# A change to a kernel

A Trainium2 kernel in Tile. Each change is traced through the code before it is run; then its result is given, and at the end why.

## The inputs

From the reference program:

~~~python
D_MODEL = 1024
BATCH = 1
SEQ = 256
DEPTH = 1
GRID_W = 64
CTX_LEN = 256
ATT_HEADS = 8
ATT_KV_HEADS = 2
ATT_GROUP = ATT_HEADS // ATT_KV_HEADS
ATT_HEAD_DIM = 64
ATT_WIDTH = ATT_HEADS * ATT_HEAD_DIM
ATT_KV_WIDTH = ATT_KV_HEADS * ATT_HEAD_DIM
WINDOW = 128
BLOCK = 128
ROPE_BASE = 10000.0
HG_WIDTH = D_MODEL // 2
HG_EXPAND = 128
HG_HEADS = HG_WIDTH // HG_EXPAND
CHUNK = 64
D_FF = 2816
N_MOD = 9
IN_WIDTH = ATT_WIDTH + 2 * ATT_KV_WIDTH + 5 * HG_WIDTH + 2 * D_MODEL
EPS = 1e-6
NEG_INF = -1e30
DEPTH_2 = 2
Q_BLOCK = 128
NEG_INF_2 = -1e30
LN_EPS = 1e-5
RMS_EPS = 1e-6
MLA_HEADS = 4
MLA_Q_RANK = 256
MLA_KV_RANK = 128
MLA_NOPE = 64
MLA_ROPE = 32
MLA_V = 64
ROPE_THETA = 10000.0
SB_HEADS = 4
SB_DIM = 64
SW_Q_HEADS = 8
SW_KV_HEADS = 2
SW_DIM = 64
SW_WINDOW = 128
DF_HEADS = 4
DF_DIM = 32
DF_VDIM = 2 * DF_DIM
A_WIDTH = MLA_HEADS * MLA_V
B_WIDTH = SB_HEADS * SB_DIM
C_WIDTH = SW_Q_HEADS * SW_DIM
D_WIDTH = DF_HEADS * DF_VDIM
N_BRANCH = 4
N_EXPERTS = 32
TOP_K = 2
def setup_inputs(seed=0):
    out = dict(first_inputs(seed))
    for name, value in second_inputs(seed + 1).items():
        if name != "x":
            out[name + "_2"] = value
    return out
def setup_inputs(seed=0):
    import zlib
    import numpy as np
    out = dict(_drawn_inputs(seed))
    spreads = {}
    factors = {'norm_pre': 3.391,
     'norm_post': 3.667,
     'attn_sink': 8.0,
     'hgrn_lb_fwd': 4.74,
     'hgrn_lb_bwd': 3.657,
     'hgrn_norm': 4.477,
     'mla_q_norm_2': 8.0,
     'mla_kv_norm_2': 8.0,
     'sw_sinks_2': 7.076,
     'df_lq1_2': 5.989,
     'df_lk1_2': 4.456,
     'df_lq2_2': 8.0,
     'df_lk2_2': 8.0,
     'df_subln_2': 8.0,
     'b_gate_2': 8.0,
     'ln1_b_2': 2.895,
     'ln2_b_2': 3.519}
    for name, (base, spread) in spreads.items():
        noise = np.random.default_rng([zlib.crc32(name.encode()), seed]).standard_normal(out[name].shape)
        drawn = base * np.exp(spread * noise) if base else spread * noise
        out[name] = __import__('jax').numpy.asarray(drawn.astype(out[name].dtype))
    for name, factor in factors.items():
        out[name] = (out[name] * factor).astype(out[name].dtype)
    return out
~~~

## The kernel

This version passes the check below. Parts that the changes do not touch are left out, as marked.

~~~python
import math
from collections import deque
from contextlib import ExitStack
import numpy as np
import concourse.bass as bass
import concourse.tile as tile
from concourse import mybir
FT = mybir.dt.float32
FR = mybir.dt.float32r
I32 = mybir.dt.int32
AF = mybir.ActivationFunctionType
OP = mybir.AluOpType
AX = mybir.AxisListType
PSUM = bass.MemoryType.PSUM
D = 1024
DT = 8
S = 256
FF = 2816
FT_N = 22
CAP = 32
# ... lines 21 to 27 stand in the diff
        self.nc = nc
        self.seq = []
        self.free = {"raw": deque(), "split": deque()}
        self.loaded = self.ready = self.taken = 0
        self.raw, self.parts, self.held, self.out = {}, {}, {}, []
        self.names = 0
        self.end = {}
    def add(self, ap, split=True, end=None):
        self.add_units([ap[i] for i in range(ap.shape[0])], split, end)
    def add_units(self, aps, split=True, end=None):
        self.seq += [(a, split) for a in aps]
        if end:
            self.end[end] = len(self.seq)
    def slots(self, kind, pool, n, until=None, **tag):
        for _ in range(n):
            self.free[kind].append((pool, f"{kind}{self.names}", self.end[until] if until else 1 << 30, tag))
            self.names += 1
# ... lines 45 to 52 left out
        kind, slot = self.held.pop(i)
# ... lines 54 to 65 left out
    def _prepare(self):
        nc = self.nc
        self._load()
        while self.ready < self.loaded:
            i = self.ready
            if self.seq[i][1]:
# ... lines 72 to 75 left out
                lo = slot[0].tile([128, 1024], FR, name=slot[1] + "l", **slot[3])
# ... lines 77 to 91 left out
    def more(self, out=None):
# ... lines 93 to 97 left out
def build(tc, A, out):
    nc = tc.nc
    es = ExitStack()
    V, SC, PE, GP = nc.vector, nc.scalar, nc.tensor, nc.gpsimd
    E = es.enter_context
    const = E(tc.tile_pool(name="const", bufs=1))
    psum = E(tc.tile_pool(name="psum", bufs=4, space=PSUM))
    st = Weights(nc)
    def pmm(tag="mm"):
        return psum.tile([128, 512], FT, name=tag, tag=tag, bufs=4)
# ... lines 108 to 111 left out
    def add(o, a, b):
        tt(o, a, b, OP.add)
    def copy_act(o, a):
        SC.activation(o, a, AF.Copy)
    def split(hi, lo, x):
        SC.activation(hi, x, AF.Copy)
        V.tensor_tensor(out=lo, in0=x, in1=hi, op=OP.subtract)
    def mm3(o, lh, ll, rh, rl, first, last):
        PE.matmul(o, lhsT=lh, rhs=rh, start=first, stop=False)
        PE.matmul(o, lhsT=lh, rhs=rl, start=False, stop=False)
        PE.matmul(o, lhsT=ll, rhs=rh, start=False, stop=last)
    def rsqrt(pool, v, n):
        t = pool.tile([128, n], I32, name="rs_t", bufs=2)
        y = pool.tile([128, n], FT, name="rs_y", bufs=4)
        w = pool.tile([128, n], FT, name="rs_w", bufs=2)
        V.tensor_scalar(t, v.bitcast(I32), 1, None, op0=OP.logical_shift_right)
        V.tensor_scalar(y.bitcast(I32), t, -1.0, float(0x5F3759DF), op0=OP.mult, op1=OP.add)
        for _ in range(3):
            V.scalar_tensor_tensor(w, y, -0.5, v, op0=OP.mult, op1=OP.mult)
            V.tensor_tensor(out=w, in0=w, in1=y, op=OP.mult)
            V.scalar_tensor_tensor(y, w, 1.5, y, op0=OP.add, op1=OP.mult)
        return y
# ... lines 134 to 136 left out
        V.tensor_scalar(t, v.bitcast(I32), 1, None, op0=OP.logical_shift_right)
# ... lines 138 to 145 left out
    GP.dma_start(out=cols, in_=A["cols"])
    ident = const.tile([128, 128], FT, name="ident")
    GP.dma_start(out=ident, in_=A["ident"])
    X = const.tile([128, 2, D], FT, name="X")
# ... lines 150 to 158 left out
    own = Weights(nc)
# ... lines 160 to 183 left out
    for d in range(DT):
# ... lines 185 to 188 left out
    st.add(A["w_out"], end="mixer")
    st.add(A["f2_in"])
    st.add(A["f2_out"], end="ffn2")
    for l in range(2):
        for n in ("ta", "fm_sw", "tb", "fm_df", "fm_sb", "fm_kr", "mla"):
            if n == "ta":
                st.add(A[n][l][0:2], "pool")
                st.add(A[n][l][2:])
            else:
                st.add(A[n][l])
# ... lines 199 to 208 stand in the diff
    st.slots("split", spl.enter_context(tc.tile_pool(name="splitp", bufs=1)), 2, "merge0")
    b1 = ExitStack()
    p1 = b1.enter_context(tc.tile_pool(name="p1", bufs=1))
    sel = p1.tile([128, 2], FT, name="sel")
    GP.dma_start(out=sel, in_=A["sel"])
    for i in range(2):
        SC.dma_start(out=X[:, i, :], in_=A["x"][i * 128:(i + 1) * 128, :])
    pc = ExitStack()
    pC = pc.enter_context(tc.tile_pool(name="pC", bufs=1, side="right"))
    C = pC.tile([128, 2, D], FT, name="C")
    for i in range(2):
        SC.dma_start(out=C[:, i, :], in_=A["ctx"][i * 128:(i + 1) * 128, :])
    tok = [X[:, 0, :], X[:, 1, :], C[:, 0, :], C[:, 1, :]]
    f = ExitStack()
    pf = f.enter_context(tc.tile_pool(name="pf", bufs=1))
    st.slots("raw", pf, 4, "first", tag="hid2", bufs=12)
    st.slots("split", pf, 4, "first", tag="hid2", bufs=12)
# ... lines 226 to 233 left out
    def ada_step(n, half, tag="ax"):
        if half == 0:
            ada_P[n] = pmm(tag)
        P = ada_P[n]
# ... lines 238 to 252 left out
        V.tensor_tensor(out=mod[:, 4 * n:4 * n + 4, :], in0=P2[:, 0:8].rearrange("p (a b) -> p a b", b=2),
                        in1=cols[:, OB + 4 * n:OB + 4 * n + 4, None].to_broadcast([128, 4, 2]), op=OP.add)
# ... lines 255 to 265 left out
    def bcast_rows(dst, c, scale=1.0):
# ... lines 267 to 272 left out
    def gate_rows(pool, i, r, w):
# ... lines 274 to 276 left out
        G = pool.tile([128, D], FT, name="G", bufs=1)
        bcast_rows(G, c, ROOT)
        return G
    def diagonal(pool, c):
        d = pool.tile([128, 128], FT, name="diag", bufs=3)
        SC.activation(d, ident, AF.Copy, scale=c)
        return d
# ... lines 284 to 290 left out
    def tile_T(x, emit, scale=None):
        for h in range(2):
            P = pmm("ax")
            P4 = P.rearrange("p (a b) -> p a b", a=4)
            for b in range(4):
                PE.matmul(P4[:, b, :], lhsT=x[:, 512 * h + 128 * b:512 * h + 128 * b + 128],
                          rhs=ident if scale is None else scale, start=True, stop=True)
            emit(4 * h, P4)
    def affine(o, p, g, b, act):
        if act:
            SC.activation(o, p, AF.Identity, bias=b, scale=g)
        else:
            V.tensor_scalar(o, p, g, b, op0=OP.mult, op1=OP.add)
    def affine_T(pool, x, i, dst, g, b, scale):
        sl = slice(128 * i, 128 * i + 128)
        def emit(d0, P):
            h = pool.tile([128, 4, 128], FT, name="h32t", bufs=2)
            for c in range(4):
                affine(h[:, c, :], P[:, c, :], g(d0 + c), b(d0 + c), d0 == 0)
            hi, lo = (dst[k][:, d0:d0 + 4, sl] for k in ("hi", "lo"))
# ... lines 311 to 316 left out
    def normed(pool, x, bufs=2):
        ss = pool.tile([128, 1], FT, name="ss", bufs=4)
        y = pool.tile([128, D], FT, name="xn", bufs=bufs)
        SC.activation(y, x, AF.Square, accum_out=ss)
        V.tensor_scalar(ss, ss, D * 1e-6, None, op0=OP.add)
        r = rsqrt1(pool, ss)
        V.tensor_scalar(y, x, r, None, op0=OP.mult)
# ... lines 324 to 335 left out
                GP.tensor_scalar(dst["hi"][:, d, :], h, 1.0, None, op0=OP.mult)
            else:
                V.tensor_copy(dst["hi"][:, d, :], h)
            V.tensor_tensor(out=dst["lo"][:, d, :], in0=h, in1=dst["hi"][:, d, :], op=OP.subtract)
        transposed_rows(ys, emit)
    class Post:
        def __init__(self, pool, x, G, y=None):
            self.pool, self.x, self.G = pool, x, G
            self.y = pool.tile([128, D], FT, name="py", bufs=2) if y is None else y
            self.sum_to = y is not None
            self.ss = pool.tile([128, 2], FT, name="pss", bufs=4)
        def half(self, h, P):
            sl = slice(512 * h, 512 * h + 512)
            y = self.y[:, sl]
            if self.sum_to:
                V.tensor_tensor(out=y, in0=P, in1=y, op=OP.add)
                P = y
            scr = self.pool.tile([128, 512], FT, name="pscr", bufs=1)
            SC.activation(scr, P, AF.Square, accum_out=self.ss[:, h:h + 1])
            (GP if self.sum_to else V).tensor_tensor(out=y, in0=P, in1=self.G[:, sl], op=OP.mult)
# ... lines 356 to 363 left out
    xT = [pf.tile([128, 2, 512], FT, name="xT", tag="Y", bufs=4) for _ in range(DT // 2)]
    ys = [normed(pf, t, 4) for t in tok]
    def rows_of(r):
        def keep(d, P):
            (copy_act if d % 2 else V.tensor_copy)(xT[d // 2][:, d % 2, 256 * r:256 * r + 256], P[:, :256])
# ... lines 369 to 381 left out
                GP.tensor_scalar(hT["hi"][:, d, :], xd, 1.0, None, op0=OP.mult)
            else:
                copy_act(hT["hi"][:, d, :], xd)
            V.tensor_tensor(out=hT["lo"][:, d, :], in0=xd, in1=hT["hi"][:, d, :], op=OP.subtract)
# ... lines 386 to 392 left out
        P = []
# ... lines 394 to 403 left out
        V.tensor_tensor(out=hd, in0=P[1][:, :n], in1=g, op=OP.mult)
# ... lines 405 to 418 left out
    P = [pmm() for _ in range(4)]
# ... lines 420 to 426 left out
    def swiglu_out(hs, ts, held=0, after=lambda u: None):
# ... lines 428 to 458 left out
    V.tensor_tensor(out=lbm, in0=lbz[:, :, 0, :], in1=lbz[:, :, 1, :], op=OP.max)
    V.tensor_tensor(out=lbe, in0=lbz, in1=lbm[:, :, None, :].to_broadcast([128, 2, 2, 4]), op=OP.subtract)
    SC.activation(lbe, lbe, AF.Exp)
    V.tensor_tensor(out=lbm, in0=lbe[:, :, 0, :], in1=lbe[:, :, 1, :], op=OP.add)
    V.reciprocal(lbm, lbm)
    V.tensor_tensor(out=lbc[:, :, 0, :], in0=lbe[:, :, 0, :], in1=lbm, op=OP.mult)
# ... lines 465 to 468 left out
        SC.dma_start(out=crow[r], in_=A["crows"][r:r + 1, :].to_broadcast([128, D]))
# ... lines 470 to 474 left out
    held = []
# ... lines 476 to 493 left out
    for j in range(2, FT_N):
        hs.append(swiglu_in(pf, hT, 512, 12))
        mod_tiles(mod_in(j))
        if j == 10:
            Y = [pf.tile([128, D], FT, name="y1", tag="Y", bufs=4) for _ in range(4)]
# ... lines 499 to 510 left out
    for r in range(2):
        ts = range(2 * r, 2 * r + 2)
        G = gate_rows(pf, 0, r, 0.5)
        posts = {t: Post(pf, tok[t], G, Y[t]) for t in ts}
        for h, t, P in swiglu_out(hs, ts, after=first_rows if r else (lambda u: mod_tiles(mod_last(u)))):
# ... lines 516 to 524 left out
    GP.dma_start(out=rows, in_=A["rows1"].to_broadcast([128, 520]))
# ... lines 526 to 530 left out
        return pt.tile(list(shape), dt, name="s2", tag="s2", bufs=7)
    t = s2()
    GP.dma_start(out=t[:, :384], in_=A["hsuf"])
    GP.tensor_scalar(Ms, t[:, :384].rearrange("p (a b) -> p a b", a=3), 1.0, None, op0=OP.mult)
    GP.tensor_scalar(ghn, ghn, 0.5, None, op0=OP.mult)
# ... lines 536 to 538 left out
        P = [pmm() for _ in ts]
# ... lines 540 to 573 left out
        V.tensor_tensor(out=qT[:, h, :], in0=p[:, :256], in1=s, op=OP.mult)
# ... lines 575 to 577 left out
    for i, P in enumerate(token_major(tiles4)):
# ... lines 579 to 584 left out
        P = pmm("ax")
# ... lines 586 to 593 left out
        V.tensor_tensor(out=kd, in0=K[i], in1=kd, op=OP.mult)
# ... lines 595 to 601 left out
        for i, P in enumerate(token_major(tiles4)):
# ... lines 603 to 623 left out
        P = pmm("ax")
# ... lines 625 to 639 left out
        P = pmm("ax")
# ... lines 641 to 652 left out
    GP.dma_start(out=rope, in_=A["rope1"])
    rperm = pt.tile([128, 128], FT, name="rperm")
    GP.dma_start(out=rperm, in_=A["rperm1"])
# ... lines 656 to 660 left out
        V.tensor_tensor(out=t, in0=P2[:, :256], in1=rope[:, 1, :], op=OP.mult)
        V.tensor_tensor(out=raw, in0=raw, in1=rope[:, 0, :], op=OP.mult)
        V.tensor_tensor(out=dst, in0=raw, in1=t, op=OP.add)
# ... lines 664 to 670 left out
    raw = s2()
# ... lines 672 to 680 left out
    pa = pc2.enter_context(tc.tile_pool(name="pa", bufs=1))
    amask = pa.tile([128, 2, 128], FT, name="amask")
    GP.dma_start(out=amask, in_=A["amask1"])
    Mh = pa.tile([128, 2, 2, 512], FR, name="Mh")
    for dr in range(2):
        for half in range(2):
# ... lines 687 to 690 left out
    GP.dma_start(out=hc_m, in_=A["hcmask"])
    ksum = pa.tile([128, 4, 256], FT, name="ksum")
    GP.tensor_tensor(out=ksum, in0=kT[:, 0], in1=kT[:, 1], op=OP.add)
# ... lines 694 to 696 left out
        P = pmm("ax")
        for k in range(4):
            PE.transpose(P[:, 128 * k:128 * k + 128], o[:, 128 * k:128 * k + 128], ident)
        sl = slice(128 * i, 128 * i + 128)
        split(dst["hi"][:, :, sl], dst["lo"][:, :, sl], P.rearrange("p (a b) -> p a b", a=4))
    def attention(i):
        nm = pa.tile([128, 8], FT, name="nmax", bufs=2)
# ... lines 704 to 729 left out
        V.tensor_tensor(out=es_, in0=sink, in1=nm, op=OP.add)
        SC.activation(es_, es_, AF.Exp)
        V.tensor_tensor(out=den, in0=den, in1=es_, op=OP.add)
        V.reciprocal(den, den)
        o = pa.tile([128, 512], FT, name="oatt", tag="pr", bufs=3)
        V.tensor_tensor(out=o.rearrange("p (h d) -> p h d", h=8), in0=PO.rearrange("p (h d) -> p h d", h=8),
                        in1=den[:, :, None].to_broadcast([128, 8, 64]), op=OP.mult)
        rows_T(oaT, i, o)
        yield
    def within(i):
# ... lines 740 to 742 left out
        for half in range(2):
# ... lines 744 to 753 left out
            for l4 in range(4):
# ... lines 755 to 772 left out
                P4 = P.rearrange("p (h t) -> p h t", h=4)
# ... lines 774 to 795 left out
    for i, P in enumerate(token_major([(hx, 0), (hx, 1)])):
        g = pR.tile([128, 512], FT, name=f"hg{i}")
        SC.activation(g, P, AF.Tanh, scale=0.5)
        V.scalar_tensor_tensor(g, g, 1.0, P, op0=OP.add, op1=OP.mult)
        GP.tensor_tensor(out=g, in0=g, in1=ghn, op=OP.mult)
# ... lines 801 to 825 left out
    GP.dma_start(out=mk, in_=A["masks2"][:, 0:2, :])
    before = pk.tile([128, 128], FT, name="before")
    GP.dma_start(out=before, in_=A["masks2"][:, 3, 256:384])
    posi = pk.tile([128, 256], I32, name="posi")
    GP.dma_start(out=posi, in_=A["positions"].to_broadcast([128, 256]))
    posqi = pk.tile([128, 2], I32, name="posqi")
    GP.dma_start(out=posqi, in_=A["positions"].rearrange("o (a p) -> p (o a)", p=128))
    g_ = ExitStack()
    pg = g_.enter_context(tc.tile_pool(name="pg", bufs=1))
    st.slots("split", pg, 2, "mixer")
    G = gate_rows(pg, 1, 0, 1.0)
    ohT, mT = ({k: pg.tile([128, n, 256], FR, name=m + k) for k in ("hi", "lo")} for m, n in (("ohT", 4), ("mT", DT)))
    for i in range(2):
        o = OP_[i]
        ss = pg.tile([128, 1], FT, name="hss", bufs=2)
        scr = pg.tile([128, 512], FT, name="pscr", bufs=1)
        SC.activation(scr, o, AF.Square, accum_out=ss)
        V.tensor_scalar(ss, ss, 1.0 / 512, 1e-6, op0=OP.mult, op1=OP.add)
        V.scalar_tensor_tensor(o, o, rsqrt1(pg, ss), HG[i], op0=OP.mult, op1=OP.mult)
# ... lines 845 to 847 left out
        GP.tensor_tensor(out=a, in0=a, in1=gd, op=OP.add)
        SC.activation(mT["hi"][:, 2 * e:2 * e + 2, :], a, AF.Copy, scale=0.5)
        V.scalar_tensor_tensor(mT["lo"][:, 2 * e:2 * e + 2, :], a, 0.5, mT["hi"][:, 2 * e:2 * e + 2, :], op0=OP.mult, op1=OP.subtract)
# ... lines 851 to 854 left out
    for i, P in enumerate(token_major([(mT, 0), (mT, 1)])):
        posts[i].half(0, P)
    for i, P in enumerate(token_tiles([(mT, 0), (mT, 1)])):
# ... lines 858 to 862 left out
    c2 = E(tc.tile_pool(name="c2", bufs=1, side="right"))
# ... lines 864 to 870 left out
    iota = c2.tile([128, 64], FT, name="iota")
# ... lines 872 to 880 left out
    def tables():
# ... lines 882 to 898 left out
        c_2 = float(np.float32(np.floor((two_pi - c_1) * 2 ** 21) / 2 ** 21))
        c_3 = two_pi - c_1 - c_2
        for i in range(2):
# ... lines 902 to 905 left out
            V.tensor_scalar(kq, kq, magic, None, op0=OP.subtract)
            V.scalar_tensor_tensor(rr, kq, -c_1, ang, op0=OP.mult, op1=OP.add)
            V.scalar_tensor_tensor(rr, kq, -c_2, rr, op0=OP.mult, op1=OP.add)
            V.scalar_tensor_tensor(rr, kq, -c_3, rr, op0=OP.mult, op1=OP.add)
            if i == 0:
                V.tensor_scalar(rr, rr, math.pi / 2, None, op0=OP.add)
            V.tensor_scalar(rr, rr, 3.1415925, -3.1415925, op0=OP.min, op1=OP.max)
# ... lines 913 to 920 stand in the diff
    class Stats:
        def __init__(self, pool, name):
            self.pool = pool
            self.sums, self.sq = (pool.tile([128, 2], FT, name=n + name) for n in ("sum", "sq"))
            self.c, self.d, self.v, self.nm = (pool.tile([128, 1], FT, name=n + name) for n in ("sc", "sd", "sv", "sm"))
        def half(self, h, x, scr):
            if h == 0:
                V.tensor_scalar(self.c, self.sums[:, 0:1], -1.0 / 512, None, op0=OP.mult)
            SC.activation(scr, x, AF.Square, bias=self.c, accum_out=self.sq[:, h:h + 1])
            if h == 0:
                V.tensor_scalar(self.sq[:, 0:1], self.sq[:, 0:1], D * 1e-5, None, op0=OP.add)
        def mean(self):
            s = self.sums
            V.tensor_scalar(self.nm, s[:, 0:1], s[:, 1:2], -1.0 / D, op0=OP.add, op1=OP.mult)
        def deviation(self):
            s, d, v = self.sums, self.d, self.v
            V.tensor_scalar(d, s[:, 1:2], s[:, 0:1], 1.0 / 32, op0=OP.subtract, op1=OP.mult)
            V.tensor_scalar(v, d, d, self.sq[:, 0:1], op0=OP.mult, op1=OP.subtract)
            V.tensor_scalar(v, v, self.sq[:, 1:2], -1.0 / D, op0=OP.subtract, op1=OP.mult)
            self.r = rsqrt1(self.pool, v)
    f = ExitStack()
    pf = f.enter_context(tc.tile_pool(name="pf2", bufs=1))
    st.slots("split", pf, 2, "ffn2")
    hs = []
    for j in range(FT_N):
        hs.append(swiglu_in(pf, hx, 256, FT_N))
        if j == 4:
            G = gate_rows(pf, 2, 0, 0.5)
            tables()
    posts = [Post(pf, tok[i], G) for i in range(2)]
    xT = x_parts("x")
    for h, i, P in swiglu_out(hs, range(2), 4):
        posts[i].half(h, P)
        if h:
            posts[i].finish()
            sl = slice(128 * i, 128 * i + 128)
            tile_T(X[:, i, :], lambda d, P: split(xT["hi"][:, d:d + 4, sl], xT["lo"][:, d:d + 4, sl], P))
# ... lines 958 to 960 left out
    U = E(tc.tile_pool(name="shared", bufs=1, side="right"))
    def unit(shape, name, dt=FT):
        return U.tile([128] + list(shape), dt, name=name, tag="u", bufs=SHARED)
    DN_ALPHA = 4.0 ** 0.25
    sw_slopes = [2.0 ** (-8.0 * (i + 1) / 8) for i in range(8)]
    df_slopes = [2.0 ** (-8.0 * (i + 1) / 4) for i in range(4)]
    for l in range(2):
        L = ExitStack()
# ... lines 969 to 978 stand in the diff
        OT = [pL.tile([128, 1280], FT, name=f"o{i}") for i in range(2)]
        at = ExitStack()
        pa = at.enter_context(tc.tile_pool(name="pa2", bufs=1))
        st.slots("split", pa, 1, f"att{l}")
        def rowin(name, shape, src):
            t = pa.tile([128] + list(shape), FT, name=name)
            GP.dma_start(out=t, in_=src)
            return t
        rw = rowin("rw", [200], A["rows2"][l:l + 1, :].to_broadcast([128, 200]))
# ... lines 988 to 993 left out
        V.tensor_reduce(lam, lsc.rearrange("p (a c) -> p a c", a=2), axis=AX.X, op=OP.add)
        SC.activation(lam, lam, AF.Exp)
# ... lines 996 to 1003 left out
        for i, P in enumerate(token_major(xt2)):
            scr = pa.tile([128, 256], FT, name="scr2", bufs=2)
# ... lines 1006 to 1027 left out
        def transposed(prs):
            PT = pmm("ax")
# ... lines 1030 to 1096 left out
        for i in range(2):
# ... lines 1098 to 1130 left out
            sq = pa.tile([128, 256], FT, name="scr2", bufs=2)
# ... lines 1132 to 1242 left out
        mo = moe_es.enter_context(tc.tile_pool(name="mo", bufs=1, side="right"))
        gb = mo.tile([128, 2, D], FT, name="gb")
        gr, br = gb[:, 0, :], gb[:, 1, :]
        at = ExitStack()
        pg = at.enter_context(tc.tile_pool(name="pg2", bufs=1))
        def small(shape, name, pool=pg):
            return pool.tile([128] + list(shape), FT, name=name)
# ... lines 1250 to 1258 left out
        g1, b1_ = lncol(l, 0), lncol(l, 1)
        g2, b2 = lncol(l, 2), lncol(l, 3)
# ... lines 1261 to 1306 left out
        def add_up(i, h, P):
            x = X[:, i, 512 * h:512 * h + 512]
            V.scalar_tensor_tensor(x, x, DN_ALPHA, P, op0=OP.mult, op1=OP.add, accum_out=rows_[i].sums[:, h:h + 1])
            scr = pg.tile([128, 512], FT, name="lscr", bufs=1)
# ... lines 1311 to 1321 left out
        def ranks(v, n, name):
            m = v.shape[1]
            gt = small([m, n, n], name + "t")
            other, own = v[:, :, None, :].to_broadcast([128, m, n, n]), v[:, :, :, None].to_broadcast([128, m, n, n])
            V.tensor_tensor(out=gt, in0=other, in1=own, op=OP.subtract)
            o = 0 if n == 4 else 16
            tri_ = lower[:, o:o + n * n].rearrange("p (a b) -> p a b", a=n)
            V.tensor_tensor(out=gt, in0=gt, in1=tri_[:, None, :, :].to_broadcast([128, m, n, n]), op=OP.is_gt)
            rk = small([m, n], name + "r")
            V.tensor_reduce(rk, gt, axis=AX.X, op=OP.add)
            return rk
        zs = small([2, 32], "z")
        def logits(i):
            rows_[i].mean()
            V.scalar_tensor_tensor(zs[:, i, :], wrs[:, 0, :], rows_[i].nm, lg[i][:, 0:32], op0=OP.mult, op1=OP.add)
            rows_[i].deviation()
            nr, r = small([1], f"nr{i}"), rows_[i].r
# ... lines 1339 to 1347 stand in the diff
            gsc = small([2, 8], "gsc")
            V.tensor_tensor(out=bias_.rearrange("p (i g) e -> p i (g e)", i=2), in0=score,
                            in1=rb[:, None, :].to_broadcast([128, 2, 32]), op=OP.add)
            rk = ranks(bias_, 4, "rk")
            V.scalar_tensor_tensor(top2, rk, 1.5, bias_, op0=OP.is_lt, op1=OP.mult)
            V.tensor_reduce(gsc.rearrange("p i g -> p (i g)"), top2, axis=AX.X, op=OP.add)
            V.tensor_scalar(rk, rk, 1.5, None, op0=OP.is_lt)
            gk = ranks(gsc, 8, "gk").rearrange("p i g -> p (i g)")
            V.scalar_tensor_tensor(selx.rearrange("p i (g e) -> p (i g) e", e=4), gk[:, :, None].to_broadcast([128, 16, 4]), 0.5,
# ... lines 1357 to 1368 stand in the diff
        for i, P in enumerate(token_tiles([(mT, 0), (mT, 1)])):
# ... lines 1370 to 1377 stand in the diff
        place = small([2, 32], "place", mo)
        V.scalar_tensor_tensor(place, PP[:, 0:64].rearrange("p (a b) -> p a b", a=2), 1.0, selx, op0=OP.add, op1=OP.mult)
        PP = pmm("ax")
        for i in range(2):
            PE.matmul(PP[:, 0:32], lhsT=cnt[:, 0, :], rhs=selx[:, i, :], start=i == 0, stop=i == 1)
        most = small([32], "most", mo)
        copy_act(most, PP[:, 0:32])
        for i in range(2):
            normed_rows(i, *nr_[i])
        at.close()
        L.close()
# ... lines 1389 to 1394 stand in the diff
        pe = r4.enter_context(tc.tile_pool(name="pe", bufs=1))
        gm, gs = small([2, 32], "gm", mo), small([2, 2], "gs", mo)
        def weights():
            V.tensor_tensor(out=gm, in0=selx, in1=score, op=OP.mult)
# ... lines 1399 to 1451 stand in the diff
            def hidden(p):
                P = quads[p]["P"]
                hs_ = pe.tile([128, 256], FT, name="ehs", bufs=2)
                SC.activation(hs_, P[:, 0:256], AF.Silu)
                V.tensor_tensor(out=hs_, in0=P[:, 256:512], in1=hs_, op=OP.mult)
                quads[p]["hs"] = hs_
            def hidden_T(p):
                PT = pmm("ax")
                for k in range(2):
                    PE.transpose(PT[:, 128 * k:128 * k + 128], quads[p]["hs"][:, 128 * k:128 * k + 128], ident)
                hT_ = pe.tile([128, 2, 128], FT, name="ehT", bufs=2)
                copy_act(hT_, PT[:, :256].rearrange("p (a b) -> p a b", a=2))
                quads[p]["hT"] = hT_
            def second(p):
                d_ = quads[p]
                d_["y"] = []
                for h in range(2):
                    P = pmm("ax")
                    ws = [w2_of(p, s, h) for s in range(4)]
                    for k in range(2):
                        for s in range(4):
                            PE.matmul(P[32 * s:32 * s + 32, :], lhsT=d_["hT"][:, k, 32 * s:32 * s + 32],
                                      rhs=ws[s](k), start=k == 0, stop=k == 1, tile_position=(0, 32 * s))
                    after()
                    yh, yl = (pe.tile([128, 512], FR, name=n, bufs=2) for n in ("yh", "yl"))
                    SC.activation(yh, P, AF.Copy, scale=d_["gsl"])
                    V.scalar_tensor_tensor(yl, P, d_["gsl"], yh, op0=OP.mult, op1=OP.subtract)
                    d_["y"].append((yh, yl))
            def combine(p):
# ... lines 1481 to 1518 stand in the diff
            return lambda k: t[:, 512 * k:512 * k + 512]
# ... lines 1520 to 1574 stand in the diff
    k, m = w.shape
    return np.ascontiguousarray(w.reshape(k // 128, 128, m // 128, 128).transpose(2, 1, 0, 3)).reshape(m // 128, 128, k)
def mov(w, n=512):
    k, m = w.shape
    w = w.reshape(k // 128, 128, m // n, n).transpose(2, 0, 1, 3).reshape(-1, 2, 128, n)
# ... lines 1580 to 1582 left out
def layout(I):
    o = {}
    o["x"] = I["x"].reshape(S, D)
    o["ctx"] = I["ctx"].reshape(S, D)
    o["ident"] = np.eye(128, dtype=np.float32)
# ... lines 1588 to 1602 left out
    at = np.cumsum([0, 512, 128, 128, 512, 512, 512, 512, 512, 1024, 1024])
# ... lines 1604 to 1628 left out
    half = 16
# ... lines 1630 to 1669 left out
    at = np.cumsum([0, 256, 128, 32, 256, 256, 256, 512, 128, 128, 256, 256, 256])
    ta, tb, fm, mla, br, gate, moe = [], [], {}, [], [], [], []
# ... lines 1672 to 1714 left out
~~~

## The check

Each version is built for the chip and then run in the instruction-level simulator with its race detector on. The run must end, and the outputs must be finite and agree with the reference within bounds. A version can fail by a data race, a semaphore race, a deadlock, NaN or inf, wrong values, a read of memory that it has not written, or a refusal by the build. The simulator fills memory that was never written with NaN and refuses most reads of bytes that still belong to an earlier tile. Tile gives a tile its slot at its first write; tiles of one tag take their slots in the order in which the code first writes them, while other ready work may be reordered; a deadlock over slots is found when the kernel is built.

## Change 1, to the kernel above

~~~diff
--- before.py
+++ after.py
@@ -21,7 +21,7 @@
 ETB = 2
 QUADS = 8
 RING3 = 10
-RING4 = 3
+RING4 = 4
 SHARED = 13
 class Weights:
     def __init__(self, nc):
@@ -199,10 +199,7 @@
         st.add(A["w_gate"][l], end=f"att{l}")
         st.add(A["w_br"][l])
         st.add(A["w_out2"][l], end=f"merge{l}")
-        order = list(range(16))
-        for p in range(QUADS):
-            order += [24 * (p + 1) + u for u in range(16) if p < QUADS - 1] + [24 * p + 16 + u for u in range(8)]
-        st.add_units([A["moe"][l, u] for u in order], False, end=f"moe{l}")
+        st.add(A["moe"][l], False, end=f"moe{l}")
     ringp = E(tc.tile_pool(name="ringp", bufs=1))
     st.slots("raw", ringp, 6)
     spl = ExitStack()
@@ -913,8 +910,16 @@
             SC.activation(cs[:, i, :], rr, AF.Sin)
         V.tensor_scalar(cs[:, 1, :], cs[:, 1, :], cols[:, OFRQ + 1:OFRQ + 2], None, op0=OP.mult)
     cosT, sinT = cs[:, 0, :], cs[:, 1, :]
+    class Halves:
+        def __init__(self, name):
+            self.t = [c2.tile([128, 4, 256], FR, name=f"{name}{h}", tag="xp", bufs=4) for h in range(2)]
+        def __getitem__(self, at):
+            p, d, t = at
+            if isinstance(d, int):
+                return self.t[d // 4][p, d % 4, t]
+            return self.t[d.start // 4][p, d.start % 4:(d.stop - 1) % 4 + 1, t]
     def x_parts(n):
-        return {k: c2.tile([128, DT, 256], FR, name=n + k, tag="x" + k) for k in ("hi", "lo")}
+        return {k: Halves(n + k) for k in ("hi", "lo")}
     def lncol(l, w):
         o = 138 + 32 * l + 8 * w
         return cols[:, o:o + 8]
@@ -969,10 +974,8 @@
         pL = L.enter_context(tc.tile_pool(name="pL", bufs=1))
         if l:
             xT = x_parts("x")
-            def keep(i):
-                sl = slice(128 * i, 128 * i + 128)
-                tile_T(X[:, i, :], lambda d, P: split(xT["hi"][:, d:d + 4, sl], xT["lo"][:, d:d + 4, sl], P))
-            second_norm(lambda i, h: None if h == 0 else keep(i))
+            with tc.tile_pool(name="pn", bufs=1) as pn:
+                norm_T(pn, xT)
             st.more()
             moe_es.close()
         xt2 = [(xT, 0), (xT, 1)]
@@ -1339,9 +1342,9 @@
             V.scalar_tensor_tensor(zs[:, i, :], zs[:, i, :], r, wrs[:, 1, :], op0=OP.mult, op1=OP.add)
             V.tensor_tensor(out=nr, in0=rows_[i].nm, in1=r, op=OP.mult)
             return nr, r
-        split_rows = []
+        sigmoid = []
         def route():
-            split_rows.append(SC.activation(zs, zs, AF.Exp, scale=-1.0))
+            sigmoid.append(SC.activation(zs, zs, AF.Exp, scale=-1.0))
             V.tensor_scalar(zs, zs, 1.0, None, op0=OP.add)
             V.reciprocal(score, zs)
             bias_, top2 = small([16, 4], "biased"), small([16, 4], "top2")
@@ -1357,12 +1360,9 @@
                                    rk, op0=OP.is_lt, op1=OP.mult)
         def normed_rows(i, nr, r):
             for h in range(2):
-                sl = slice(512 * h, 512 * h + 512)
-                x = X[:, i, sl]
-                with tc.issue_after(split_rows[0].ins) if i or h else ExitStack():
+                x = X[:, i, 512 * h:512 * h + 512]
+                with tc.issue_after(sigmoid[0].ins):
                     SC.activation(x, x, AF.Identity, bias=nr, scale=r)
-                    copy_act(xh[:, i, sl], x)
-                split_rows.append(GP.tensor_tensor(out=xl[:, i, sl], in0=x, in1=xh[:, i, sl], op=OP.subtract))
         for i, P in enumerate(token_major([(mT, 0), (mT, 1)])):
             add_up(i, 0, P)
         nr_ = []
@@ -1370,8 +1370,6 @@
             add_up(i, 1, P)
             nr_.append(logits(i))
         route()
-        xs = x_parts("s")
-        xh, xl = (xs[k].rearrange("p (i a) b -> p i (a b)", i=2) for k in ("hi", "lo"))
         PP = pmm("ax")
         PE.matmul(PP[:, 0:64], lhsT=cnt[:, 1, :], rhs=selx.rearrange("p i e -> p (i e)"), start=True, stop=False)
         PE.matmul(PP[:, 32:64], lhsT=cnt[:, 0, :], rhs=selx[:, 0, :], start=False, stop=True)
@@ -1389,6 +1387,7 @@
         spl.close()
         r4 = ExitStack()
         st.slots("raw", U, 4, f"moe{l}", tag="u", bufs=SHARED)
+        st.slots("raw", c2, 4, f"moe{l}", tag="xp", bufs=4)
         if RING4:
             st.slots("raw", r4.enter_context(tc.tile_pool(name="ring4", bufs=1)), RING4, f"moe{l}")
         st.more()
@@ -1399,53 +1398,48 @@
             V.tensor_reduce(gs[:, 0, :], gm, axis=AX.X, op=OP.add)
             V.reciprocal(gs[:, 1, :], gs[:, 0, :])
             V.tensor_tensor(out=gm, in0=gm, in1=gs[:, 1, :, None].to_broadcast([128, 2, 32]), op=OP.mult)
-        def expert_pass(place, w13_of, w2_of, after, acc):
-            groups, quads = {}, {}
-            def group(q):
-                OH = pe.tile([128, 2, 8, CAP], FR, name="OH", bufs=2)
+        def expert_pass(place, w13_of, w2_of, after, main):
+            quads = {}
+            def gather(p):
+                OH = pe.tile([128, 2, 4, CAP], FT, name="OH", bufs=2)
                 for i in range(2):
-                    V.tensor_tensor(out=OH[:, i], in0=iota[:, None, :CAP].to_broadcast([128, 8, CAP]),
-                                    in1=place[:, i, 8 * q:8 * q + 8, None].to_broadcast([128, 8, CAP]), op=OP.is_equal)
-                groups[q] = OH.rearrange("p i e s -> p i (e s)"), {}
-            def gather(q, h):
-                OH, xg = groups[q]
-                xg[h] = pe.tile([128, 4, 256], FT, name="xg", bufs=3)
-                for b in range(0, 4, 2):
+                    V.tensor_tensor(out=OH[:, i], in0=iota[:, None, :CAP].to_broadcast([128, 4, CAP]),
+                                    in1=place[:, i, 4 * p:4 * p + 4, None].to_broadcast([128, 4, CAP]), op=OP.is_equal)
+                OH = OH.rearrange("p i e s -> p i (e s)")
+                xg = pe.tile([128, DT, 128], FT, name="xg", bufs=2)
+                for h in range(2):
                     P = pmm("ax")
-                    for c in range(2):
-                        d = 4 * h + b + c
-                        n = 0
+                    for b in range(4):
+                        d = 4 * h + b
                         for i in range(2):
-                            for part in (xh, xl):
-                                PE.matmul(P[:, 256 * c:256 * c + 256], lhsT=part[:, i, 128 * d:128 * d + 128], rhs=OH[:, i, :],
-                                          start=n == 0, stop=n == 3)
-                                n += 1
-                    for c in range(2):
-                        d = 4 * h + b + c
-                        affine(xg[h][:, b + c, :], P[:, 256 * c:256 * c + 256], g1[:, d:d + 1], b1_[:, d:d + 1], b)
+                            PE.matmul(P[:, 128 * b:128 * b + 128], lhsT=X[:, i, 128 * d:128 * d + 128], rhs=OH[:, i, :],
+                                      start=i == 0, stop=i == 1)
+                    for b in range(4):
+                        d = 4 * h + b
+                        affine(xg[:, d, :], P[:, 128 * b:128 * b + 128], g1[:, d:d + 1], b1_[:, d:d + 1], h)
+                return OH, xg
             def prepare(p):
-                OH = groups[p // 2][0][:, :, 128 * (p % 2):128 * (p % 2) + 128]
+                OH, xg = gather(p)
                 PT = pmm("ax")
                 for i in range(2):
-                    PE.transpose(PT[:, 128 * i:128 * i + 128], OH[:, i, :].bitcast(FT), ident)
+                    PE.transpose(PT[:, 128 * i:128 * i + 128], OH[:, i, :], ident)
                 for i in range(2):
-                    PE.matmul(PT[:, 256:260], lhsT=OH[:, i, :].bitcast(FT), rhs=gm[:, i, 4 * p:4 * p + 4],
+                    PE.matmul(PT[:, 256:260], lhsT=OH[:, i, :], rhs=gm[:, i, 4 * p:4 * p + 4],
                               start=i == 0, stop=i == 1)
                 ohT = pe.tile([128, 256], FR, name="ohT", bufs=3)
                 copy_act(ohT, PT[:, :256])
                 gsl = pe.tile([128, 1], FT, name="gsl", bufs=3)
                 for s in range(4):
                     V.tensor_copy(gsl[32 * s:32 * s + 32, :], PT[32 * s:32 * s + 32, 256 + s:257 + s])
-                quads[p] = {"ohT": ohT, "gsl": gsl, "P": pmm("ax")}
+                quads[p] = {"xg": xg, "ohT": ohT, "gsl": gsl, "P": pmm("ax")}
             def first(p, us):
-                P, xg = quads[p]["P"], groups[p // 2][1]
-                o = 128 * (p % 2)
+                P, xg = quads[p]["P"], quads[p]["xg"]
                 for u in us:
                     ws = [w13_of(p, s, u) for s in range(4)]
                     for kk in range(2):
                         k = 2 * u + kk
                         for s in range(4):
-                            PE.matmul(P[32 * s:32 * s + 32, :], lhsT=xg[k // 4][:, k % 4, o + 32 * s:o + 32 * s + 32],
+                            PE.matmul(P[32 * s:32 * s + 32, :], lhsT=xg[:, k, 32 * s:32 * s + 32],
                                       rhs=ws[s](kk), start=k == 0, stop=k == DT - 1,
                                       tile_position=(0, 32 * s))
                     after()
@@ -1481,38 +1475,28 @@
                 d_ = quads.pop(p)
                 for h in range(2):
                     for i in range(2):
-                        o = acc[2 * i + h] if acc else pmm("ax")
                         for n, y in enumerate(d_["y"][h]):
-                            PE.matmul(o, lhsT=d_["ohT"][:, 128 * i:128 * i + 128], rhs=y,
-                                      start=n == 0 and (p == 0 or not acc), stop=n == 1 and (p == QUADS - 1 or not acc))
-                        if not acc:
-                            x = X[:, i, 512 * h:512 * h + 512]
-                            V.scalar_tensor_tensor(x, o, 1.0 / DN_ALPHA, x, op0=OP.mult, op1=OP.add)
-            group(0)
-            if acc:
+                            PE.matmul(acc[2 * i + h], lhsT=d_["ohT"][:, 128 * i:128 * i + 128], rhs=y,
+                                      start=main and n == 0 and p == 0, stop=main and n == 1 and p == QUADS - 1)
+            if main:
                 weights()
-            for h in range(2):
-                gather(0, h)
             prepare(0)
-            first(0, range(4))
             for p in range(QUADS):
-                q = p // 2 + 1
+                first(p, range(4))
+                if p - 1 in quads:
+                    combine(p - 1)
                 hidden(p)
-                if q < QUADS // 2:
-                    if p % 2 == 0:
-                        group(q)
-                    gather(q, p % 2)
-                if p < QUADS - 1:
+                pause = main and p == 3
+                if p < QUADS - 1 and not pause:
                     prepare(p + 1)
-                    first(p + 1, (0, 1))
-                if p:
-                    combine(p - 1)
                 hidden_T(p)
-                if p < QUADS - 1:
-                    first(p + 1, (2, 3))
                 second(p)
-                if acc and p in (1, QUADS - 2):
-                    residual(int(p > 1))
+                if pause:
+                    combine(p)
+                    more_rounds()
+                    prepare(p + 1)
+                if main and p >= QUADS - 2:
+                    residual(p - QUADS + 2)
             combine(QUADS - 1)
         def taken(*_):
             t = st.take()
@@ -1520,55 +1504,88 @@
         acc = [pmm() for _ in range(4)]
         cm = small([9], "cm", mo)
         rounds = mo.tile([128, 1], I32, name="rounds")
+        V.tensor_reduce(cm[:, 7:8], most, axis=AX.X, op=OP.max)
+        V.tensor_scalar(cm[:, 0:7], iota[:, 0:7], float(CAP), cm[:, 7:8], op0=OP.mult, op1=OP.is_lt)
+        V.tensor_reduce(cm[:, 8:9], cm[:, 0:7], axis=AX.X, op=OP.add)
+        V.tensor_copy(rounds, cm[:, 8:9])
+        rest = small([2, 32], "rest", mo)
+        V.tensor_copy(rest, place)
         def residual(step):
             if step == 0:
-                V.tensor_reduce(cm[:, 7:8], most, axis=AX.X, op=OP.max)
-                V.tensor_scalar(cm[:, 0:7], iota[:, 0:7], float(CAP), cm[:, 7:8], op0=OP.mult, op1=OP.is_lt)
-                V.tensor_reduce(cm[:, 8:9], cm[:, 0:7], axis=AX.X, op=OP.add)
-                V.tensor_copy(rounds, cm[:, 8:9])
-                with tc.issue_after(split_rows[-1].ins):
-                    for i in range(2):
-                        for c, op in ((gr, OP.mult), (br, OP.add)):
-                            GP.tensor_tensor(out=X[:, i, :], in0=X[:, i, :], in1=c, op=op)
-            else:
+                for i in range(2):
+                    for c, op in ((gr, OP.mult), (br, OP.add)):
+                        V.tensor_tensor(out=X[:, i, :], in0=X[:, i, :], in1=c, op=op)
+            elif step == 1:
                 rows_of_norm(2)
-        expert_pass(place, taken, taken, st.more, acc)
-        nr = nc.values_load(rounds[0:1, 0:1], min_val=0, max_val=S // CAP - 1)
-        with tc.For_i(0, nr, 1):
-            def own(i):
-                def part(k):
-                    t = pe.tile([128, 512], FT, name="ow", bufs=1)
-                    nc.sync.dma_start(out=t, in_=A["moe"][l, i, :, 512 * k:512 * k + 512])
-                    return t
-                return part
-            V.tensor_scalar(place, place, -float(CAP), None, op0=OP.add)
-            expert_pass(place, lambda p, s, u: own(24 * p + 4 * u + s), lambda p, s, h: own(24 * p + 16 + 4 * h + s), lambda: None, None)
-        stats2 = [Stats(mo, f"b{i}") for i in range(2)]
-        scr2 = pe.tile([128, 512], FT, name="ow", bufs=1)
-        for i in range(2):
+        def more_rounds():
+            nr = nc.values_load(rounds[0:1, 0:1], min_val=0, max_val=S // CAP - 1)
+            with tc.For_i(0, nr, 1):
+                def own(i):
+                    def part(k):
+                        t = pe.tile([128, 512], FT, name="ow", bufs=1)
+                        nc.sync.dma_start(out=t, in_=A["moe"][l, i, :, 512 * k:512 * k + 512])
+                        return t
+                    return part
+                V.tensor_scalar(rest, rest, -float(CAP), None, op0=OP.add)
+                expert_pass(rest, lambda p, s, u: own(24 * p + 4 * u + s), lambda p, s, h: own(24 * p + 16 + 4 * h + s),
+                            lambda: None, False)
+        expert_pass(place, taken, taken, st.more, True)
+        sums, sq = small([2, 2], "sumb", mo), small([2, 2], "sqb", mo)
+        half_c, nm, dv, var = (small([2], n, mo) for n in ("scb", "smb", "sdb", "svb"))
+        for h in range(2):
+            for i in range(2):
+                x = X[:, i, 512 * h:512 * h + 512]
+                V.scalar_tensor_tensor(x, x, DN_ALPHA, acc[2 * i + h], op0=OP.mult, op1=OP.add, accum_out=sums[:, i, h:h + 1])
+                if h == 0:
+                    V.tensor_scalar(half_c[:, i:i + 1], sums[:, i, 0:1], -1.0 / 512, None, op0=OP.mult)
+                scr = pe.tile([128, 512], FT, name="ow", bufs=1)
+                SC.activation(scr, x, AF.Square, bias=half_c[:, i:i + 1], accum_out=sq[:, i, h:h + 1])
+        V.tensor_tensor(out=nm, in0=sums[:, :, 0], in1=sums[:, :, 1], op=OP.add)
+        V.tensor_scalar(nm, nm, -1.0 / D, None, op0=OP.mult)
+        V.tensor_tensor(out=dv, in0=sums[:, :, 1], in1=sums[:, :, 0], op=OP.subtract)
+        V.scalar_tensor_tensor(dv, dv, 1.0 / D, dv, op0=OP.mult, op1=OP.mult)
+        V.scalar_tensor_tensor(var, sq[:, :, 0], D * 1e-5, sq[:, :, 1], op0=OP.add, op1=OP.add)
+        V.tensor_tensor(out=var, in0=var, in1=dv, op=OP.subtract)
+        V.tensor_scalar(var, var, 1.0 / D, None, op0=OP.mult)
+        def norm_T(pool, xT):
+            for i in range(2):
+                SC.activation(X[:, i, :], X[:, i, :], AF.Identity, bias=nm[:, i:i + 1])
+            r = rsqrt(pool, var, 2)
+            diag = [diagonal(pool, r[:, i:i + 1]) for i in range(2)]
             for h in range(2):
-                x = X[:, i, 512 * h:512 * h + 512]
-                V.scalar_tensor_tensor(x, x, DN_ALPHA, acc[2 * i + h], op0=OP.mult, op1=OP.add, accum_out=stats2[i].sums[:, h:h + 1])
-                stats2[i].half(h, x, scr2)
-        def second_norm(then):
+                for i in range(2):
+                    sl = slice(128 * i, 128 * i + 128)
+                    P = pmm("ax")
+                    P4 = P.rearrange("p (a b) -> p a b", a=4)
+                    for b in range(4):
+                        d = 4 * h + b
+                        PE.matmul(P4[:, b, :], lhsT=X[:, i, 128 * d:128 * d + 128], rhs=diag[i], start=True, stop=True)
+                    t = pool.tile([128, 4, 128], FT, name="h32t", bufs=2)
+                    for b in range(4):
+                        affine(t[:, b, :], P4[:, b, :], g2[:, 4 * h + b:4 * h + b + 1], b2[:, 4 * h + b:4 * h + b + 1], i == 0)
+                    hi, lo = (xT[k][:, 4 * h:4 * h + 4, sl] for k in ("hi", "lo"))
+                    (V.tensor_copy if i else copy_act)(hi, t)
+                    V.tensor_tensor(out=lo, in0=t, in1=hi, op=OP.subtract)
             for i in range(2):
-                stats2[i].mean()
+                V.scalar_tensor_tensor(X[:, i, :], X[:, i, :], r[:, i:i + 1], gr, op0=OP.mult, op1=OP.mult)
+                GP.tensor_tensor(out=X[:, i, :], in0=X[:, i, :], in1=br, op=OP.add)
+        def norm_rows():
+            for i in range(2):
                 for h in range(2):
                     x, sl = X[:, i, 512 * h:512 * h + 512], slice(512 * h, 512 * h + 512)
-                    SC.activation(x, x, AF.Identity, bias=stats2[i].nm)
-                    GP.tensor_tensor(out=x, in0=x, in1=gr[:, sl], op=OP.mult)
-                stats2[i].deviation()
+                    V.scalar_tensor_tensor(x, x, nm[:, i:i + 1], gr[:, sl], op0=OP.add, op1=OP.mult)
+            r = rsqrt(mo, var, 2)
+            for i in range(2):
                 for h in range(2):
                     x, sl = X[:, i, 512 * h:512 * h + 512], slice(512 * h, 512 * h + 512)
-                    V.scalar_tensor_tensor(x, x, stats2[i].r, br[:, sl], op0=OP.mult, op1=OP.add)
-                    then(i, h)
+                    V.scalar_tensor_tensor(x, x, r[:, i:i + 1], br[:, sl], op0=OP.mult, op1=OP.add)
+                    (nc.sync if h else nc.scalar).dma_start(out=out[128 * i:128 * i + 128, sl], in_=x)
         r4.close()
         spl = ExitStack()
         if l == 0:
             st.slots("split", spl.enter_context(tc.tile_pool(name="splitp", bufs=1)), 2, "merge1")
         else:
-            second_norm(lambda i, h: nc.sync.dma_start(out=out[128 * i:128 * i + 128, 512 * h:512 * h + 512],
-                                                       in_=X[:, i, 512 * h:512 * h + 512]))
+            norm_rows()
             moe_es.close()
     es.close()
 def stat(w):
~~~

### Trace

1. Hunks in order.
- `RING4` 3 to 4: one more 4 KiB raw slot.
- `moe` units are queued in natural order.
- `Halves`: `xT` becomes four 4 KiB tiles, tag `xp`, `bufs=4`.
- Layer 1 opens with `norm_T` in pool `pn`.
- `split_rows` is renamed; `xh`, `xl` and `xs` are removed.
- Four raw slots join tag `xp`.
- `gather` works per quad and reads `X` in fp32; `OH` is FT; `xg` is `[128,8,128]`, `bufs=2`.
- `combine` always accumulates into `acc`.
- New loop order; the `For_i` moves to `p == 3` and uses `rest`.
- `residual` moves to `p` = 6, 7.
- New second-norm statistics, `norm_T`, `norm_rows`.

2. Does the take order match the queue? Main pass, `p=0`: `first` takes 16 units (u outer, s inner), 0..15; `second` takes 8, 16..23. `p=3` takes 72..95 and `p=7` takes 168..191. These equal `24*p + 4*u + s` and `24*p + 16 + 4*h + s` in `own`. The inner pass passes `lambda: None` and takes nothing from `st`, so the count is undisturbed.

3. Is `X` changed before `gather` has finished with it? `gather` now reads `X[:, i, 128*d:...]`, which `normed_rows` leaves normalised without gain; `affine` applies `g1`, `b1_`. The overwrite is `residual(0)`, called at `p=6` (6-8+2 = 0). In that trip `prepare(7)` is traced before `second(6)` and `residual(0)`. The extra rounds sit at `p=3`. Every gather therefore precedes the write, and Tile tracks the write-after-read. `residual(1)` at `p=7` reloads `gr`/`br` through `rows_of_norm(2)` (body left out) after `residual(0)` has read them.

4. Gather groups in PSUM. One `ax` bank holds four groups, `b`=0..3, each `start=i==0`, `stop=i==1`, issued one after the other. The Trainium skill, "PSUM — Partial Sum Buffer", states that a first matmul clears bits over the bank but leaves data. Its warning concerns two groups open at once; group `b` is complete before `b+1` starts, so the finished columns keep their sums. `affine(..., h)` gives the `h=0` bank to VectorE alone and the `h=1` bank to ScalarE alone. Both operands are FT in SBUF, K=128, N=128.

5. Does `acc` survive the loop? `combine(0)`, in trip `p=1`, issues `start=True` once per bank (`main and n == 0 and p == 0`) over all 128 partitions and 512 columns, which sets every bit. Inside the loop `main` is False, so all writes add. `acc` holds the four `mm` banks, and the `start` flags in the loop fall on `ax` banks only. The old path added `o/DN_ALPHA` to `x` and later scaled by `DN_ALPHA`; adding straight into `acc` gives the same sum. With zero trips the group continues at `combine(4)`. The first read comes after `combine(7)`.

6. Slots in `pe` and `ax`, by trip.
- `p=0`: `first(0)` writes its `P`; `-1 in quads` is false; `hidden` frees `P`; `prepare(1)` takes `OH` and `xg` slot 2; `second(0)` fills both `yh` and both `yl` slots.
- `p=1`: `combine(0)` frees `yh`/`yl` before `second(1)` needs them. `xg(2)` needs the slot of `xg(0)`, whose last reader was `first(0)`.
- `ohT` and `gsl` have at most two live of three.
- `quads[p]["P"]` gets its bank at its first write in `first(p)`; every earlier `ax` tile has its readers traced before that.
- `p=3`: `prepare(4)` is skipped and `combine(3)` pops the quad. No `OH`, `xg`, `ohT`, `gsl`, `yh`, `yl` or `ax` tile is live on entry to `For_i`, so the body finds all its slots. `prepare(4)` follows the loop.
- `p=4`: `3 in quads` is false, so no double combine. The final `combine(7)` closes the pass.
Among the tiles live across the loop are `acc`, `X`, `gm`, `place`, `rest` and prefetched weights, none in a tag that the body allocates.

7. `rest` and `rounds`. `rest` is written by `V.tensor_copy(rest, place)` before the pass; only `rest` is lowered by 32 per trip, so quads 4..7 of the main pass still see `place`. `rounds` is computed from `most` before `values_load`. `gm` is written by `weights()` ahead of `prepare(0)` in the main pass.

8. Can tag `xp` deadlock? `xT` fills all four slots. The old `xs` took the single-slot tags of `xT` just after `route()`, so the readers of `xT` end before that point, and the raw slots are added later still. Sizes agree: 4×256×4 = 4096 bytes against 1024×4. The slots carry `until="moe{l}"`, so no later unit is meant to enter them (the test is in left-out lines), and `norm_T` writes its four tiles after the last moe reader. The consumers of `xT` are left out. The printed indexings `d:d+4` with d = 0, 4 map to `0:4` of tile 0 or 1.

9. Variance. Both halves use the bias `-s0/512`. The mean differs from it by (s1-s0)/1024, so the excess is 1024×that² = (s1-s0)²/1024, which is `dv * (1/D) * dv`. Then `var = (sq0 + D*1e-5 + sq1 - dv)/D`. `half_c[:, i]` is written at `h=0` before its first use as bias. `nm = -(s0+s1)/D`. Each new VectorE instruction has at most one PSUM input.

10. `rsqrt(pool, var, 2)`: `w = -0.5*y*v*y`, `y = (w+1.5)*y`, three steps from the magic seed, with `var` positive through the epsilon. The result is finite.

11. `norm_T`. It runs in trip `l=1` before `g2, b2` are rebound, so it uses the columns of layer 0, and before `moe_es.close()`, so `nm`, `var`, `gr`, `br` are live. `lhsT=X[:, i, 128d:]` with `rhs=diag[i]` yields feature × token scaled by `r`; `g2` is per feature, now the partition. Two `diag` tiles are live of three. All four (h, i) pairs write both `hi` and `lo`, so `xT` is fully written. The row form `X*r*gr + br` is traced after the matmuls; its GpSimd add touches SBUF only. `norm_rows` computes `(x+nm)*gr*r + br` and stores four disjoint blocks of `out`.

12. Removed ordering. `issue_after(split_rows[-1])` ordered GpSimd work that is gone; the residual now runs on VectorE under data dependencies.

13. Space in the moe phase: `ring4` +4 KiB, `OH` 4 to 2 KiB, `xg` 12 to 8 KiB, the `xp` tiles of `c2` unchanged at 16 KiB; net about -2 KiB. `pn` needs about 6 KiB while `ring4` and `pe` are closed.

14. Weighing. No fault follows from the printed lines. The riskiest new access is the in-place write of `X` against the gathers that now read it directly; `if main and p >= QUADS - 2`, placed after `prepare(p + 1)`, closes it. Next is the open `acc` group across `For_i`, closed by `start=main and ...`. The remaining doubt lies in the unseen indexings of `Halves` and the builder's handling of a loop in mid-pass. The forecast is a pass.

Verdict before the run: it passes the check (chance of passing: 74 in 100).

### Result

The version passed the check. It also gave the right result on a Trainium2 chip.

## Why change 1 passed

A near version deadlocked:

~~~text
DeadlockException: Deadlock detected!
Tile OH_12443 (needed by I-12430, BassTileLoopBlock from kernel.py::1529) is waiting for a slot of tag 'OH' (without tag= or offset=, a tile's tag is its name) of pool 'pe' (bufs=2); only 1 of that tag's slots is held (by OH_12263), but this control-flow block can't start until as many are free as its body uses.
Tile raw47_14081 (needed by I-14082, InstDMACopy from kernel.py::62) is waiting for a slot of tag 'u' of pool 'shared' (bufs=13); all of that tag's slots are held by raw35_12333, raw36_12335, raw37_12349, raw38_12351, raw39_12353, raw40_12355, raw41_12365, raw42_12367, raw43_12369, raw44_12399, raw45_12401, raw46_12403, raw47_12212.
[cut]
~~~

From that version to this one (the hunks that bear on the fault; 3 others are left out):

~~~diff
--- before.py
+++ after.py
@@ -1400,26 +1400,25 @@
             V.tensor_tensor(out=gm, in0=gm, in1=gs[:, 1, :, None].to_broadcast([128, 2, 32]), op=OP.mult)
         def expert_pass(place, w13_of, w2_of, after, main):
-            groups, quads = {}, {}
-            def group(q):
-                OH = pe.tile([128, 2, 8, CAP], FT, name="OH", bufs=2)
+            quads = {}
+            def gather(p):
+                OH = pe.tile([128, 2, 4, CAP], FT, name="OH", bufs=2)
                 for i in range(2):
-                    V.tensor_tensor(out=OH[:, i], in0=iota[:, None, :CAP].to_broadcast([128, 8, CAP]),
-                                    in1=place[:, i, 8 * q:8 * q + 8, None].to_broadcast([128, 8, CAP]), op=OP.is_equal)
-                groups[q] = OH.rearrange("p i e s -> p i (e s)"), {}
-            def gather(q, h):
-                OH, xg = groups[q]
-                xg[h] = pe.tile([128, 4, 256], FT, name="xg", bufs=3)
-                for b in range(0, 4, 2):
+                    V.tensor_tensor(out=OH[:, i], in0=iota[:, None, :CAP].to_broadcast([128, 4, CAP]),
+                                    in1=place[:, i, 4 * p:4 * p + 4, None].to_broadcast([128, 4, CAP]), op=OP.is_equal)
+                OH = OH.rearrange("p i e s -> p i (e s)")
+                xg = pe.tile([128, DT, 128], FT, name="xg", bufs=2)
+                for h in range(2):
                     P = pmm("ax")
-                    for c in range(2):
-                        d = 4 * h + b + c
+                    for b in range(4):
+                        d = 4 * h + b
                         for i in range(2):
-                            PE.matmul(P[:, 256 * c:256 * c + 256], lhsT=X[:, i, 128 * d:128 * d + 128], rhs=OH[:, i, :],
+                            PE.matmul(P[:, 128 * b:128 * b + 128], lhsT=X[:, i, 128 * d:128 * d + 128], rhs=OH[:, i, :],
                                       start=i == 0, stop=i == 1)
-                    for c in range(2):
-                        d = 4 * h + b + c
-                        affine(xg[h][:, b + c, :], P[:, 256 * c:256 * c + 256], g1[:, d:d + 1], b1_[:, d:d + 1], b)
+                    for b in range(4):
+                        d = 4 * h + b
+                        affine(xg[:, d, :], P[:, 128 * b:128 * b + 128], g1[:, d:d + 1], b1_[:, d:d + 1], h)
+                return OH, xg
             def prepare(p):
-                OH = groups[p // 2][0][:, :, 128 * (p % 2):128 * (p % 2) + 128]
+                OH, xg = gather(p)
                 PT = pmm("ax")
                 for i in range(2):
@@ -1481,28 +1479,23 @@
                             PE.matmul(acc[2 * i + h], lhsT=d_["ohT"][:, 128 * i:128 * i + 128], rhs=y,
                                       start=main and n == 0 and p == 0, stop=main and n == 1 and p == QUADS - 1)
-            group(0)
             if main:
                 weights()
-            for h in range(2):
-                gather(0, h)
             prepare(0)
             for p in range(QUADS):
-                q = p // 2 + 1
                 first(p, range(4))
-                if p:
+                if p - 1 in quads:
                     combine(p - 1)
                 hidden(p)
-                if main and p == QUADS - 3:
-                    more_rounds()
-                if q < QUADS // 2:
-                    if p % 2 == 0:
-                        group(q)
-                    gather(q, p % 2)
-                if p < QUADS - 1:
+                pause = main and p == 3
+                if p < QUADS - 1 and not pause:
                     prepare(p + 1)
                 hidden_T(p)
                 second(p)
-                if main and p >= QUADS - 3:
-                    residual(p - QUADS + 3)
+                if pause:
+                    combine(p)
+                    more_rounds()
+                    prepare(p + 1)
+                if main and p >= QUADS - 2:
+                    residual(p - QUADS + 2)
             combine(QUADS - 1)
         def taken(*_):
~~~

The change moves the `For_i` into the middle of the main expert pass, and the loop body allocates the same `pe` tags as that pass. The rule comes from the message: for a tag whose tiles the body allocates itself, a control-flow block cannot start until as many slots are free as its body uses.

In the near version `more_rounds()` ran at `p == QUADS - 3`, which is 5. `group(3)` had written an `OH` at `p=4`. Its remaining readers, `gather(3, 1)`, `prepare(6)` and `prepare(7)`, stood after the loop. One of the two slots, likely `OH_12263`, could be freed only after the loop, and the loop needed both to start. The wait of `raw47_14081` on tag `u` is likely a consequence: the weights in those slots are read after the loop.

Here `OH` is made and consumed inside `prepare`. `if p < QUADS - 1 and not pause` skips `prepare(4)`, and `combine(p)` pops quad 3 before `more_rounds()`. Every reader of an `OH`, `xg`, `ohT`, `gsl`, `ehs`, `ehT`, `yh`, `yl` or `ax` tile written before the loop therefore precedes the loop. `if p - 1 in quads` stops a second `combine(3)`. The original kernel was protected by placing its loop after the whole pass. How many trips the loop ran is not shown.

The trace in hindsight. Step 6 decided the case: it found `prepare(4)` skipped, quad 3 popped and no tile of the body's tags live on entry, the condition the near version broke. Step 14 ranked the write of `X` and the open `acc` group above this risk. The result settles that the builder accepts a loop in mid-pass and that the unseen indexings of `Halves` work. It does not show that any extra round added into `acc`, since the trip count is not given. Steps 2, 3 and 8 rested partly on left-out lines: `take`, `rows_of_norm`, the `until` test and the readers of `xT`.

To carry over. When a `For_i` is placed inside a pipelined pass whose pool tags its body also allocates, list for each tag the tiles written before the loop and read after it, and check that the slots left free cover what the body uses.
